# A change to a kernel

A Trainium2 kernel in raw Bass. Each change is traced through the code before it is run; then its result is given, and at the end why.

## The inputs

From the reference program:

~~~python
D_MODEL = 1024
BATCH = 1
SEQ = 512
DEPTH = 1
CHUNK = 64
N_LEFT_CHUNKS = 8
BAND = (N_LEFT_CHUNKS + 1) * CHUNK
D_MIX = D_MODEL
D_ATTN = D_MIX // 2
HEAD_DIM = 64
N_HEADS = D_ATTN // HEAD_DIM
D_POOL = D_MIX - D_ATTN
POOL_WINDOWS = (2, 4, 8, 16)
N_POOL_GROUPS = len(POOL_WINDOWS)
POOL_GROUP_DIM = D_POOL // N_POOL_GROUPS
REL_CLIP = 128
N_REL = 2 * REL_CLIP + 1
D_FF = 2816
D_IN = 3 * D_ATTN + D_POOL
EPS = 1e-6
NEG_INF = -1e30
N_DIFF_HEADS = 4
DIFF_HEAD_DIM = 64
DIFF_V_DIM = 2 * DIFF_HEAD_DIM
DIFF_WIDTH = N_DIFF_HEADS * DIFF_V_DIM
N_MLSTM_HEADS = 4
MLSTM_QK_DIM = 64
MLSTM_V_DIM = 128
MLSTM_WIDTH = N_MLSTM_HEADS * MLSTM_V_DIM
MIX_WIDTH = DIFF_WIDTH + MLSTM_WIDTH
CONV_WIDTH = 4
Q_BLOCK = 128
D_FF_2 = 4 * D_MODEL
ROPE_THETA = 10000.0
IN_WIDTH = sum(IN_SIZES)
IN_OFFSETS = tuple(int(o) for o in np.cumsum(IN_SIZES)[:-1])
CONV_CH = 2 * N_MLSTM_HEADS * MLSTM_QK_DIM
_drawn_inputs = setup_inputs
def setup_inputs(seed=0):
    out = dict(first_inputs(seed))
    for name, value in second_inputs(seed + 1).items():
        if name != "x":
            out[name + "_2"] = value
    return out
def setup_inputs(seed=0):
    import zlib
    import numpy as np
    out = dict(_drawn_inputs(seed))
    spreads = {}
    factors = {'q_norm': 4.405, 'k_norm': 4.821, 'conv_b_2': 8.0, 'b_igate_2': 8.0, 'lambda_k2_2': 6.17}
    for name, (base, spread) in spreads.items():
        noise = np.random.default_rng([zlib.crc32(name.encode()), seed]).standard_normal(out[name].shape)
        drawn = base * np.exp(spread * noise) if base else spread * noise
        out[name] = __import__('jax').numpy.asarray(drawn.astype(out[name].dtype))
    for name, factor in factors.items():
        out[name] = (out[name] * factor).astype(out[name].dtype)
    return out
~~~

## The kernel

This version passes the check below. Parts that the changes do not touch are left out, as marked.

~~~python
from contextlib import ExitStack
import numpy as np
import concourse.bass as bass
from concourse import mybir
ALU = mybir.AluOpType
ACT = mybir.ActivationFunctionType
F32 = mybir.dt.float32
F32R = mybir.dt.float32r
P = 128
S = 512
TT = S // P
D = 1024
DT = D // P
# ... lines 14 to 18 left out
HEADS = 8
DH = 4
MH = 4
# ... lines 22 to 24 left out
MV = 130
WSLOTS = 6
RING = 4
BANKS = 4
AHEAD = 2
C_IDENT, C_FLIP, C_SWAP, C_HSUM, C_ONES, C_MASKT, C_CAUSAL = (128 * i for i in range(7))
# ... lines 31 to 60 left out
def numbered(sizes):
    first, n = {}, 0
    for name, size in sizes:
        first[name] = n
        n += size
    return first, n
FT = FF // P
FT2 = FF2 // P
BLK, NBLK = numbered([
# ... lines 70 to 83 stand in the diff
GEN, _ = numbered([("f1", 8), ("m1", 8), ("f2", 8), ("m2", 8), ("f3", 8)])
SQ, _ = numbered([("f1", 8), ("m1", 8), ("f2", 8), ("m2", 16), ("post1", 8), ("f3", 8), ("post2", 8)])
# ... lines 86 to 89 left out
def build(nc, t):
    with ExitStack() as ctx:
        def sb(name, shape, dt=F32, stack=ctx):
# ... lines 93 to 99 stand in the diff
            with ExitStack() as s:
                over.append(sb(f"region{r}_f32", [P, 16, S], F32, s))
            part.append(sb(f"region{r}", [P, 16 if r < 2 else 18, S], F32R))
        w_raw, w_low = [], []
        for r in range(RING):
            with ExitStack() as s:
# ... lines 106 to 111 left out
        rstd = sb("rstd", [P, S])
# ... lines 113 to 117 left out
        r_col = sb("r_col", [P, 4 * TT])
        eps_col = sb("eps_col", [P, 1])
        head_std = sb("head_std", [P, TT * 2 * HEADS])
        head_rstd = sb("head_rstd", [P, TT * 2 * HEADS])
# ... lines 122 to 131 left out
        diff_gain = sb("diff_gain", [P, 1])
        mlstm_gain = sb("mlstm_gain", [P, MH])
# ... lines 134 to 152 left out
                bias = sb("bias", [P, 2, S], F32, s2)
# ... lines 154 to 156 left out
        with ExitStack() as s:
            max_rows = sb("max_rows", [36, S], F32R, s)
            rstd_rows = sb("rstd_rows", [36, S], F32R, s)
# ... lines 160 to 162 left out
            floor_col = sb("floor_col", [P, TT, MH], F32, s)
# ... lines 164 to 166 left out
            with ExitStack() as s2:
# ... lines 168 to 170 left out
                rope_s = sb("rope_s", [P, 2, S], F32, s2)
            with ExitStack() as s2:
                d_s = sb("d_s", [P, 2, S], F32, s2)
                d_p = sb("d_p", [P, 6, S], F32, s2)
                d_mask = sq_sum[:, 0, :]
                d_min = sb("d_min", [P, 32], F32, s2)
                d_sum = sb("d_sum", [P, 32], F32, s2)
                d_rec = sb("d_rec", [P, 32], F32, s2)
                d_lam = sb("d_lam", [P, 16], F32, s2)
# ... lines 180 to 188 stand in the diff
        x_tok = over[2][:, 0:8, :].rearrange("p a b -> p (a b)").rearrange("p (t d) -> p t d", t=TT)
        qk_raw = over[2][:, 8:16, :]
# ... lines 191 to 199 stand in the diff
            return turned[:, low, first:first + step * q + 1:step, :]
        def turned_keys(h, k, low):
            first = 6 * k + 1 if h % 2 == 0 else 5 * (3 - k)
            return turned[:, low, first:first + TT - k, :].rearrange("p b n -> p (b n)")
        flat2 = part[2][:].rearrange("p a b -> p (a b)")
        mv_hi = flat2[:, 0:TT * MH * MV].rearrange("p (k h c) -> p k h c", k=TT, h=MH)
        mv_lo = flat2[:, TT * MH * MV:TT * MH * MV + TT * S].rearrange("p (k n) -> p k n", k=TT)
# ... lines 207 to 215 stand in the diff
        ident_in, const_in = sem("ident_in"), sem("const_in")
        small_in, rel_in, toep_in = sem("small_in"), sem("rel_in"), [sem("toep_in0"), sem("toep_in1")]
        rel_padded, rel_stored = sem("rel_padded"), sem("rel_stored")
        consts_made, small_made = sem("consts_made"), sem("small_made")
        w_hi, w_lo, w_used = sem("w_hi"), sem("w_lo"), sem("w_used")
        acc_ready, acc_free = sem("acc_ready"), sem("acc_free")
        x_new, xt_hi, xt_lo = sem("x_new"), sem("xt_hi"), sem("xt_lo")
        sq_ready, sq_added = sem("sq_ready"), sem("sq_added")
# ... lines 224 to 226 left out
        ev_hi = sem("ev_hi")
# ... lines 228 to 235 left out
        CI = lambda c, n=P, rows=P: const[0:rows, c:c + n]
        def split3(pe, out, a_hi, a_lo, b_hi, b_lo, start, stop, new_block=False):
            mm = pe.matmul(out, a_hi, b_hi, start=start, stop=False)
            if new_block:
                mm.then_inc(w_used, 1)
            pe.matmul(out, a_hi, b_lo, start=False, stop=False)
            return pe.matmul(out, a_lo, b_hi, start=False, stop=stop)
# ... lines 243 to 248 left out
        def block_ready(pe, b, it=None, step=0):
            pe.wait_ge(w_lo, b + 1 if it is None else it * step + (b + 1))
# ... lines 251 to 256 left out
        def w_tiles(b, width=P):
            hi, lo = w_high[b % RING], w_low[b % RING]
            return (hi[:].rearrange("p (k n) -> p k n", n=width), lo[:].rearrange("p (k n) -> p k n", n=width))
        def fetch(sp, b, src, it=None, step=0, width=P):
# ... lines 261 to 303 left out
        def sp_rows(sp, name, m, col0):
            for j in range(4):
                fetch(sp, BLK[name] + j, w_dram[m][:, 2 * j:2 * j + 2, col0:col0 + S], width=S)
        out_stored, x_spilled, x_returned, y_final = sem("out_stored"), sem("x_spilled"), sem("x_returned"), sem("out_tile_ready")
        x_spill = [nc.dram_tensor(f"x_spill{i}", [P, DT, S], F32).ap() for i in range(2)]
        rel_pad_dram = nc.dram_tensor("rel_padded_rows", [HEADS, 384], F32).ap()
# ... lines 310 to 313 left out
        e_rturned, e_rows_hi, e_rows_lo = sem("d_rstd_turned"), sem("d_rows_hi"), sem("d_rows_lo")
# ... lines 315 to 320 left out
        x_scaled = sem("x_scaled")
        g_abs, g_exp, g_ln, g_rows, g_turn, g_cols = (sem(n) for n in (
            "gate_abs", "gate_exp", "gate_ln", "gate_rows_ready", "gate_turned", "gate_cols_ready"))
        rope_in_sem = sem("rope_tables_in")
        rows_filled = sem("rows_filled")
        r_perm, r_cos = sem("rope_swapped"), sem("rope_cos_ready")
        r_full, r_hi, r_lo = sem("rope_ready"), sem("rope_hi"), sem("rope_lo")
        e_score, e_biased, e_exp, e_prob, e_turned, e_thi, e_tlo, e_out, e_sq, e_copied, e_stat, e_std, e_rec, e_bc, e_full, e_hi, e_lo = (
# ... lines 329 to 336 stand in the diff
                                    "num_copied", "variance_ready", "std_ready", "num_scaled", "num_turned",
# ... lines 338 to 340 left out
        def _(sp):
            sp.dma_start(const[:, 0:P], t["const"][:, 0:P]).then_inc(ident_in, 16)
            for c in range(4):
                cols = slice(2 * P * c, 2 * P * (c + 1))
# ... lines 345 to 365 left out
            with nc.allow_non_contiguous_dma("eight columns of w_in_2"):
                sp.dma_start(gw[:, :, 0:MH], w_dram["w_in_2"][:, :, 3072:3076]).then_inc(landed[b % RING], 16)
                sp.dma_start(gw[:, :, 32:32 + MH], w_dram["w_in_2"][:, :, 3076:3080]).then_inc(gate_in, 16)
# ... lines 369 to 376 stand in the diff
            sp_up(sp, "f3_up1", ("w_up_2",), HALF, HALF)
# ... lines 378 to 385 left out
        def _(act):
# ... lines 387 to 557 left out
            def turned_hi(u, ready, done, out_sem):
                h, q = divmod(u, TT)
                act.wait_ge(ready, u + 1)
                if h >= 2:
                    act.wait_ge(out_sem, h - 1)
                act.copy(turned_unit(h, q, 0),
                         bank[6 + u % 2][:, 0:(q + 1) * P].rearrange("p (k n) -> p k n", n=P)).then_inc(done, 1)
# ... lines 565 to 624 left out
            for i in range(TT):
                act.wait_ge(acc_ready, RES["dv"] + i + 1)
                act.activation(part[2][:, i, :], bank[(RES["dv"] + i) % BANKS][:], ACT.Identity,
                               scale=r_col[:, TT + i:TT + i + 1]).then_inc(ev_hi, 1)
            def d_expo(u):
                n = (u // 2 % TT + 1) * P
                act.wait_ge(e_biased, u + 1)
                if u >= 6:
                    act.wait_ge(e_turned, u // 2 - 2)
                act.activation(d_p[:, u % 6, 0:n], d_s[:, u % 2, 0:n], ACT.Exp, scale=-1.0,
                               bias=d_min[:, u:u + 1], accum_out=d_sum[:, u:u + 1]).then_inc(e_exp, 1)
            def d_square(h):
                act.wait_ge(e_out, h + 1)
# ... lines 638 to 677 stand in the diff
                if u >= 3:
# ... lines 679 to 688 stand in the diff
            def m_squares(h, half):
                act.wait_ge(m_ncp, 2 * h + half + 1)
                for j in (2 * half, 2 * half + 1):
                    i = TT * h + j
                    if i >= 8:
# ... lines 694 to 714 stand in the diff
                if n > 0:
                    split_hi(BLK["out2"] + n + AHEAD)
                act.wait_ge(acc_free, RES["out2"] + n + 1)
                square(SQ["post1"] + n, mixed[:, n, :])
            split_hi(BLK["f3_up0"] + 2)
# ... lines 720 to 742 left out
        def _(dve):
            chained = [0]
            def link(ins):
                chained[0] += 1
                ins.then_inc(v1, 1)
                dve.wait_ge(v1, chained[0])
            def split_lo(b, it=None, step=0):
                if it is None:
                    if b >= NBLK:
                        return
                    dve.wait_ge(w_hi, b + 1)
                else:
                    dve.wait_ge(w_hi, it * step + (b + 1))
                for piece in block_parts(b, it):
                    last = dve.tensor_tensor(piece(w_low[b % RING]), piece(w_raw[b % RING]), piece(w_high[b % RING]).bitcast(F32),
                                             ALU.subtract)
                last.then_inc(w_lo, 1)
            def result(r):
                dve.wait_ge(acc_ready, r + 1)
                return bank[r % BANKS]
# ... lines 763 to 840 left out
            def small_products():
                dve.wait_ge(small_in, 16 * len(SMALL))
                for i in range(2):
                    last = dve.tensor_tensor(lam_pr[0:64, i:i + 1], lam_in[0:64, 2 * i:2 * i + 1],
                                             lam_in[0:64, 2 * i + 1:2 * i + 2], ALU.mult)
                last.then_inc(lam_made, 1)
# ... lines 847 to 852 stand in the diff
                link(dve.tensor_scalar(neg_lam[:], neg_lam[:], -LAM_INIT, None, ALU.add))
# ... lines 854 to 933 left out
            def turned_lo(u, hi_sem, lo_sem):
                h, q = divmod(u, TT)
                dve.wait_ge(hi_sem, u + 1)
                dve.tensor_tensor(turned_unit(h, q, 1),
                                  bank[6 + u % 2][:, 0:(q + 1) * P].rearrange("p (k n) -> p k n", n=P),
                                  turned_unit(h, q, 0).bitcast(F32), ALU.subtract).then_inc(lo_sem, 1)
# ... lines 940 to 1049 left out
            def d_min_of(u):
                n = (u // 2 % TT + 1) * P
                dve.wait_ge(e_score, u + 1)
                if u >= 2:
                    dve.wait_ge(e_exp, u - 1)
                dve.tensor_tensor_reduce(out=d_s[:, u % 2, 0:n], in0=bank[4 + u % 2][:, 0:n],
                                         in1=d_mask[:, S - n:S], scale=1.0, scalar=3e38, op0=ALU.add,
                                         op1=ALU.min, accum_out=d_min[:, u:u + 1]).then_inc(e_biased, 1)
            def d_combine(w):
                n = (w % TT + 1) * P
                p0, p1 = d_p[:, 2 * w % 6, 0:n], d_p[:, 2 * w % 6 + 1, 0:n]
                dve.wait_ge(e_exp, 2 * w + 2)
                link(dve.reciprocal(d_rec[:, 2 * w:2 * w + 2], d_sum[:, 2 * w:2 * w + 2]))
                link(dve.tensor_scalar(d_lam[:, w % 16:w % 16 + 1], d_rec[:, 2 * w + 1:2 * w + 2], neg_lam[:], None, ALU.mult))
                link(dve.tensor_scalar(p0, p0, d_rec[:, 2 * w:2 * w + 1], None, ALU.mult))
                dve.scalar_tensor_tensor(p0, p1, d_lam[:, w % 16:w % 16 + 1], p0, ALU.mult, ALU.add).then_inc(e_prob, 1)
            def d_copy(h):
                dve.wait_ge(e_sq, h + 1)
                dve.tensor_copy(o_diff[:, h, :], bank[h % 2][:]).then_inc(e_copied, 1)
            def convolve(i):
                o, y = c_acc[:, i, :], mqk_raw[:, i, :]
                link(dve.tensor_scalar(o, y, conv_w[:, CONV - 1, i:i + 1], conv_b[:, i:i + 1], ALU.mult, ALU.add))
                for back in range(1, CONV):
                    ins = dve.scalar_tensor_tensor(o[:, back:], y[:, 0:S - back], conv_w[:, CONV - 1 - back, i:i + 1], o[:, back:], ALU.mult, ALU.add)
# ... lines 1074 to 1132 stand in the diff
                n = S - u % TT * P
                dve.wait_ge(m_exp, u + 1)
                dve.wait_ge(m_score, u + 1)
                dve.tensor_tensor(m_e[:, u % 3, 0:n], m_e[:, u % 3, 0:n], bank[4 + u % 2][:, 0:n], ALU.mult).then_inc(m_prod, 1)
            def m_low(u):
                dve.wait_ge(m_phi, u + 1)
                dve.tensor_tensor(weight_lo(u), m_e[:, u % 3, 0:S - u % TT * P], weight_hi(u).bitcast(F32), ALU.subtract).then_inc(m_plo, 1)
# ... lines 1140 to 1146 stand in the diff
                if u < MH * TT:
# ... lines 1148 to 1155 stand in the diff
            den, floor = num[:, :, P], floor_col[:].rearrange("p t h -> p h t")
            dve.wait_ge(m_floor, 1)
            dve.wait_ge(m_ncp, 2 * MH)
            per_head = lambda a: a.rearrange("p (h t) -> p h t", h=MH)
            link(dve.scalar_tensor_tensor(per_head(m_dn[:]), per_head(den), -1.0, floor, ALU.mult, ALU.max))
# ... lines 1161 to 1163 left out
            dve.scalar_tensor_tensor(m_dn[:], m_dn[:], EPS, m_ss[:], ALU.mult, ALU.add).then_inc(m_var, 1)
            dve.wait_ge(m_std, 1)
            link(dve.reciprocal(m_fac[:], m_dn[:]))
            def m_scale(h):
                if h >= 2:
                    dve.wait_ge(m_turned, h - 1)
                dve.tensor_tensor(m_tok[:, h % 2, :, :], num[:, TT * h:TT * (h + 1), 0:P],
                                  m_fac[:, TT * h:TT * (h + 1)].rearrange("p (t a) -> p t a", a=1).broadcast_to([P, TT, P]),
# ... lines 1172 to 1185 stand in the diff
                    m_scale(h + 1)
                m_gated(h)
# ... lines 1188 to 1190 left out
            for n in range(DT):
                if n > 0:
                    split_lo(BLK["out2"] + n + AHEAD)
                acc = result(RES["out2"] + n)
# ... lines 1195 to 1222 left out
            def link(ins):
                stepped[0] += 1
                ins.then_inc(pool_step, 1)
                pool.wait_ge(pool_step, stepped[0])
# ... lines 1227 to 1272 left out
        def _(pe):
            def parts(region, k):
                return part[region][:, k, :], part[region][:, 8 + k, :]
            def finish(mm):
                mm.then_inc(acc_ready, 1)
# ... lines 1278 to 1405 left out
            def turn_rstd(dst, n, ready, done):
                pe.wait_ge(ready, 1)
                for t_ in range(TT):
                    mm = pe.transpose(dst[0:n, t_ * P:(t_ + 1) * P], head_rstd[:, n * t_:n * (t_ + 1)], CI(C_IDENT))
                mm.then_inc(done, 1)
# ... lines 1411 to 1511 left out
            finish(tile(BLK["gate"], RES["gate"], x_in2, need=lambda k: pe.wait_ge(xt_lo, GEN["m2"] + k + 1), m=36))
# ... lines 1513 to 1535 left out
            def d_scores(u):
                w, c = divmod(u, 2)
                h, q = divmod(w, TT)
                n, rows_ = (q + 1) * P, slice(64 * c, 64 * c + 64)
# ... lines 1540 to 1543 left out
            def head_sums(dst, h, squares):
                for t_ in range(TT):
                    mm = pe.matmul(dst[:, MH * t_ + h:MH * t_ + h + 1], squares[:, t_ * P:(t_ + 1) * P], const[:, C_ONES:C_ONES + 1],
                                   start=True, stop=True)
                return mm
            def spread4(dst, h, rows):
                return pe.matmul(dst[:], select4[:, P * h:P * (h + 1)], rows[:], start=True, stop=True)
# ... lines 1551 to 1556 stand in the diff
                if w < 4 * DH:
                    d_scores(2 * w)
# ... lines 1559 to 1624 stand in the diff
                return (part[1][:, 4 + k, :], part[1][:, 12 + k, :]) if k < 4 else (part[0][:, k - 4, :], part[0][:, 4 + k, :])
            def mix2_in(k):
                if k < 4:
                    pe.wait_ge(e_lo, k + 1)
                else:
                    pe.wait_ge(m_lo, k - 3)
            def m_turn(h):
                pe.wait_ge(m_scaled, h + 1)
                if h == 0:
                    pe.wait_ge(m_prod, MH * TT)
                if h >= 2:
                    pe.wait_ge(m_norm, h - 1)
                for t_ in range(TT):
                    mm = pe.transpose(bank[4 + h % 2][:, t_ * P:(t_ + 1) * P], m_tok[:, h % 2, t_, :], CI(C_IDENT))
# ... lines 1639 to 1644 stand in the diff
                    m_turn(k - 2)
            for k in range(4, DT):
                if k < 6:
                    m_turn(k - 2)
                side_by_side("out2", 3, k, mix2, mix2_in)
# ... lines 1650 to 1652 left out
            src = lambda k: parts(1, k)
# ... lines 1654 to 1683 left out
~~~

## The check

Each version is built for the chip and then run in the instruction-level simulator with its race detector on. The run must end, and the outputs must be finite and agree with the reference within bounds. A version can fail by a data race, a semaphore race, a deadlock, NaN or inf, wrong values, a read of memory that it has not written, or a refusal by the build. The simulator fills memory that was never written with NaN and refuses most reads of bytes that still belong to an earlier tile. The race detector takes semaphore waits and drains, with what follows from them, as order. Queue order serves between TensorE's matmuls and transposes, except in the row-tile case below; on another engine it does not order a compute instruction's write after an earlier compute instruction's read, whatever the distance. It also counts as data races, when nothing orders them, two engines on one PSUM bank and 32-partition quadrant, reads included; two matmuls from different row tiles of one tiling mode into one bank and quadrant; and two Pool instructions in which different Q7 cores both read or both write the same 16 partitions, the cores being counted from each operand's start partition. A wait on an engine's compute instruction covers its earlier compute instructions. Most reads of SBUF or PSUM bytes last written under another tensor's name are refused, padding included.

## Change 1, to the kernel above

~~~diff
--- before.py
+++ after.py
@@ -70,14 +70,14 @@
     ("f1_up0", 2 * HALF), ("f1_dn0", 2 * DT), ("f1_up1", 2 * (FT - HALF)), ("f1_dn1", DT),
     ("qk", 8), ("v", 4), ("u", 4), ("poolw", 1), ("out1", 8),
     ("f2_up0", 2 * HALF), ("f2_dn0", 2 * DT), ("f2_up1", 2 * (FT - HALF)), ("f2_dn1", DT),
-    ("gate", 1), ("dqk", 8), ("dv", 4), ("mqk", 4), ("mo", 4), ("mv", 4), ("out2", 8),
+    ("gate", 1), ("dqk", 8), ("dv", 4), ("mqk", 4), ("mv", 4), ("mo", 4), ("out2", 8),
     ("f3_up0", HALF), ("f3_dn0", 2 * DT), ("f3_up1", HALF), ("f3_dn1", 2 * DT)])
 RES, NRES = numbered([
     ("input", 8),
     ("f1_up0", 2 * HALF), ("f1_dn0", DT), ("f1_up1", 2 * (FT - HALF)), ("f1_dn1", DT),
     ("qk", 8), ("v", 4), ("u", 4), ("poolw", 4), ("out1", 8),
     ("f2_up0", 2 * HALF), ("f2_dn0", DT), ("f2_up1", 2 * (FT - HALF)), ("f2_dn1", DT),
-    ("gate", 1), ("dqk", 8), ("dv", 4), ("mqk", 4), ("mo", 4), ("mv", 4), ("out2", 8),
+    ("gate", 1), ("dqk", 8), ("dv", 4), ("mqk", 4), ("mv", 4), ("mo", 4), ("out2", 8),
     ("f3_up0", HALF), ("f3_dn0", DT), ("f3_up1", HALF), ("f3_dn1", DT), ("final", 8)])
 HID, NHID = numbered([("f1_up0", HALF), ("f1_up1", FT - HALF), ("f2_up0", HALF), ("f2_up1", FT - HALF),
                       ("f3_up0", HALF), ("f3_up1", HALF)])
@@ -93,7 +93,9 @@
             return stack.enter_context(nc.sbuf_tensor(name, shape, dt))
         def sem(name):
             return ctx.enter_context(nc.semaphore(name))
-        x = sb("x", [P, DT, S])
+        with ExitStack() as s:
+            x = sb("x", [P, DT, S], F32, s)
+        x_low = sb("x_low", [P, DT, S], F32R)
         part = []
         over = []
         for r in range(3):
@@ -180,9 +182,9 @@
                 d_full = d_s
                 c_acc = sb("c_acc", [P, 4, S], F32, s2)
             with ExitStack() as s2:
-                m_num = sb("m_num", [P, MH, 2, 2 * MV], F32, s2)
                 m_e = sb("m_e", [P, 3, S], F32, s2)
                 m_dm = sb("m_dm", [P, 2, TT, P], F32, s2)
+                m_num = sb("m_num", [P, MH, 2, 2 * MV], F32, s2)
                 m_tok = sb("m_tok", [P, 2, TT, P], F32, s2)
                 m_sqs = sq[:].rearrange("p a (b n) -> p (a b) n", n=P)
                 m_full = m_e
@@ -191,9 +193,10 @@
         mixed = over[2][:, 0:8, :]
         x_back = over[1][:, 0:8, :]
         out_tok = over[0][:, 0:8, :].rearrange("p a b -> p (a b)").rearrange("p (t d) -> p t d", t=TT)
-        o_diff = over[1][:, 0:4, :]
+        o_diff = over[1][:, 4:8, :]
         mqk_raw = x[:, 0:4, :]
-        sig = x[:, 4:8, :]
+        gate_o = x[:, 0:4, :]
+        mv_raw = x[:, 4:8, :]
         turned = part[2][:, 8:18, :].rearrange("p a b -> p (a b)").rearrange("p (s b n) -> p s b n", s=2, n=P)
         def turned_unit(h, q, low):
             first, step = (q + 1, 5) if h % 2 == 0 else (15 - 5 * q, 6)
@@ -207,9 +210,11 @@
         def weight_hi(u):
             return part[2][:, 9 + u % WSLOTS, 0:S - u % TT * P]
         def weight_lo(u):
-            return part[0][:, (4, 5, 6, 7, 12, 13)[u % WSLOTS], 0:S - u % TT * P]
+            slot = u % WSLOTS
+            whole = part[2][:, 15 + slot, :] if slot < 3 else x_low[:, 2 + slot, :]
+            return whole[:, 0:S - u % TT * P]
         def num_bank(h, j):
-            return ((6, 7), (0, 1))[h % 2][j // 2]
+            return (6, 7, 1)[(2 * h + j // 2) % 3]
         bank = [ctx.enter_context(nc.psum_tensor(f"bank{i}", [P, S], F32)) for i in range(8)]
         landed = [sem(f"landed{r}") for r in range(RING)]
         x_in = [sem(f"x_in{c}") for c in range(4)]
@@ -329,8 +334,9 @@
             sem("d_" + n) for n in ("scores_ready", "scores_masked", "exp_ready", "probs_ready", "probs_turned",
                                     "turned_hi", "turned_lo", "out_ready", "sq_ready", "out_copied", "stat_added",
                                     "std_ready", "rstd_ready", "bc_ready", "normed", "normed_hi", "normed_lo"))
-        c_sum, c_act, c_hi, c_lo, mo_z, mo_sig = (sem(n) for n in (
-            "conv_ready", "conv_silu", "conv_hi", "conv_lo", "gate_o_ready", "gate_o_sigmoid"))
+        c_sum, c_tanh, c_act, c_hi, c_lo, mo_tanh = (sem(n) for n in (
+            "conv_ready", "conv_tanh", "conv_silu", "conv_hi", "conv_lo", "gate_o_tanh"))
+        mv_hi_ready, mv_lo_ready = sem("mv_hi_ready"), sem("mv_lo_ready")
         m_bc, m_score, m_diag, m_exp, m_prod, m_phi, m_plo, m_pv, m_floor, m_nsq, m_ncp, m_var, m_std, m_scaled, m_turned, m_norm, m_hi, m_lo = (
             sem("m_" + n) for n in ("rows_spread", "scores_ready", "diag_ready", "exp_ready", "weights_ready",
                                     "weights_hi", "weights_lo", "values_added", "floor_ready", "num_sq_ready",
@@ -369,8 +375,8 @@
             sp_cols(sp, "dqk", "w_in_2", 8, 0)
             sp_rows(sp, "dv", "w_in_2", 1024)
             sp_cols(sp, "mqk", "w_in_2", 4, 1536)
+            sp_rows(sp, "mv", "w_in_2", 2048)
             sp_cols(sp, "mo", "w_in_2", 4, 2560)
-            sp_rows(sp, "mv", "w_in_2", 2048)
             sp_cols(sp, "out2", "w_out_2", 8, 0)
             sp_up(sp, "f3_up0", ("w_up_2",), 0, HALF)
             sp_down(sp, "f3_dn0", "w_down_2", 0, HALF)
@@ -638,40 +644,6 @@
                 if h >= 2:
                     act.wait_ge(e_stat, h - 1)
                 act.activation(sq[:, h % 2, :], bank[h % 2][:], ACT.Square).then_inc(e_sq, 1)
-            for w in range(4 * DH + 8):
-                if w < 4 * DH:
-                    if w % 2 == 0:
-                        split_hi(BLK["mqk"] + w // 2 + AHEAD)
-                    d_expo(2 * w)
-                    d_expo(2 * w + 1)
-                if 2 <= w < 4 * DH + 2:
-                    turned_hi(w - 2, e_turned, e_thi, e_out)
-                if w >= 11 and (w - 11) % TT == 0:
-                    d_square((w - 11) // TT)
-            act.wait_ge(e_stat, DH)
-            act.activation(head_std[:, 0:TT * DH], bank[2][:, 0:TT * DH], ACT.Sqrt, scale=1.0 / P, bias=eps_col[:]).then_inc(e_std, 1)
-            for i in range(2):
-                split_hi(BLK["mv"] + i + AHEAD)
-            for i in range(4):
-                act.wait_ge(c_sum, i + 1)
-                act.activation(c_acc[:, i, :], c_acc[:, i, :], ACT.Silu).then_inc(c_act, 1)
-            act.wait_ge(e_rturned, 1)
-            act.copy(rstd_rows[0:DH, :], bank[6][0:DH, :]).then_inc(e_rows_hi, 1)
-            for i in range(4):
-                act.wait_ge(c_act, i + 1)
-                act.activation(part[1][:, 8 + i, :], c_acc[:, i, :], ACT.Copy, scale=0.125 if i < 2 else 1.0).then_inc(c_hi, 1)
-            act.wait_ge(acc_free, RES["mo"] + 4)
-            for i in range(4):
-                act.activation(sig[:, i, :], sig[:, i, :], ACT.Sigmoid).then_inc(mo_sig, 1)
-            for h in range(DH):
-                act.wait_ge(e_full, h + 1)
-                act.copy(part[1][:, 4 + h, :], d_full[:, h % 2, :]).then_inc(e_hi, 1)
-            for i in range(TT):
-                act.wait_ge(acc_ready, RES["mv"] + i + 1)
-                act.activation(mv_hi[:, i, :, 0:P], bank[(RES["mv"] + i) % BANKS][:].rearrange("p (h c) -> p h c", h=MH), ACT.Identity,
-                               scale=r_col[:, TT + i:TT + i + 1]).then_inc(ev_hi, 1)
-            act.wait_ge(g_cols, 1)
-            act.activation(floor_col[:], comb_col, ACT.Exp, scale=-1.0).then_inc(m_floor, 1)
             def m_expo(u):
                 h, k = divmod(u, TT)
                 act.wait_ge(m_diag, h + 1)
@@ -679,10 +651,51 @@
                     act.wait_ge(m_plo, u - 2)
                 last = act.activation(m_e[:, u % 3, 0:P], m_dm[:, h % 2, k, :], ACT.Exp, bias=a_col[:, k, h:h + 1])
                 if k < TT - 1:
-                    last = act.activation(m_e[:, u % 3, P:S - k * P], bank[2 + h % 2][:, (k + 1) * P:], ACT.Exp, bias=a_col[:, k, h:h + 1])
+                    last = act.activation(m_e[:, u % 3, P:S - k * P], bank[0][:, (k + 1) * P:], ACT.Exp, bias=a_col[:, k, h:h + 1])
                 last.then_inc(m_exp, 1)
+            def conv_hi(i):
+                act.wait_ge(c_act, i + 1)
+                act.wait_ge(e_score, 8 * (i + 1))
+                act.activation(part[1][:, 8 + i, :], c_acc[:, i, :], ACT.Copy, scale=0.0625 if i < 2 else 0.5).then_inc(c_hi, 1)
+            def value_hi(k):
+                if k == 0:
+                    act.wait_ge(e_out, DH)
+                act.wait_ge(acc_free, RES["mv"] + k + 1)
+                act.copy(mv_hi[:, k, :, 0:P], mv_raw[:, k, :].rearrange("p (h c) -> p h c", h=MH)).then_inc(mv_hi_ready, 1)
+            for w in range(4 * DH + 8):
+                if w in (0, 2, 4, 6, 8):
+                    split_hi(BLK["mqk"] + w // 2 + AHEAD)
+                if w < 4 * DH:
+                    d_expo(2 * w)
+                    d_expo(2 * w + 1)
+                if w == 9:
+                    split_hi(BLK["mv"] + 3)
+                if 2 <= w < 4 * DH + 2:
+                    turned_hi(w - 2, e_turned, e_thi, e_out)
+                if 10 <= w < 14:
+                    act.wait_ge(c_sum, w - 9)
+                    act.activation(mqk_raw[:, w - 10, :], c_acc[:, w - 10, :], ACT.Tanh, scale=0.5).then_inc(c_tanh, 1)
+                if w in (13, 14, 15, 17):
+                    conv_hi((13, 14, 15, 17).index(w))
+                if w == 20:
+                    act.wait_ge(g_cols, 1)
+                    act.activation(floor_col[:], comb_col, ACT.Exp, scale=-1.0).then_inc(m_floor, 1)
+                    split_hi(BLK["mo"])
+                if w == 21:
+                    split_hi(BLK["mo"] + 1)
+                if w == 22:
+                    m_expo(0)
+                if w == 4 * DH + 7:
+                    value_hi(0)
+                if w >= 11 and (w - 11) % TT == 0:
+                    d_square((w - 11) // TT)
+            value_hi(1)
+            act.wait_ge(e_stat, DH)
+            act.activation(head_std[:, 0:TT * DH], bank[2][:, 0:TT * DH], ACT.Sqrt, scale=1.0 / P, bias=eps_col[:]).then_inc(e_std, 1)
             def m_high(u):
                 act.wait_ge(m_prod, u + 1)
+                if u == 0:
+                    act.wait_ge(e_out, DH)
                 if u >= WSLOTS:
                     act.wait_ge(m_pv, (u - WSLOTS) // TT * TT + TT)
                 act.copy(weight_hi(u), m_e[:, u % 3, 0:S - u % TT * P]).then_inc(m_phi, 1)
@@ -694,21 +707,35 @@
                         act.wait_ge(m_nsq, i - 7)
                     act.activation(m_sqs[:, i % 8, :], m_num[:, h, half, j % 2 * MV:j % 2 * MV + P], ACT.Square, scale=float(P) ** -0.5,
                                    accum_out=m_ss[:, i:i + 1]).then_inc(m_nsq, 1)
-            m_expo(0)
+            def gate_tanh(i):
+                act.wait_ge(acc_free, RES["mo"] + i + 1)
+                act.activation(gate_o[:, i, :], gate_o[:, i, :], ACT.Tanh, scale=0.5).then_inc(mo_tanh, 1)
+            def d_normed_hi(h):
+                act.wait_ge(e_full, h + 1)
+                act.copy(part[1][:, 4 + h, :], d_full[:, h % 2, :]).then_inc(e_hi, 1)
             for u in range(MH * TT + 5):
                 if u + 1 < MH * TT:
                     m_expo(u + 1)
+                if u < 2:
+                    value_hi(u + 2)
                 if u < MH * TT:
                     m_high(u)
-                if u in (3, 6, 9):
-                    split_hi(BLK["out2"] + u // 3 - 1)
+                if u == 3:
+                    act.wait_ge(e_rturned, 1)
+                    act.copy(rstd_rows[0:DH, :], bank[2][0:DH, :]).then_inc(e_rows_hi, 1)
+                if u in (2, 6, 9, 12, 15):
+                    split_hi(BLK["mo"] + 2 + (2, 6, 9, 12, 15).index(u))
+                if u in (6, 8, 10, 12):
+                    d_normed_hi(u // 2 - 3)
+                if u in (5, 9, 13, 17):
+                    gate_tanh(u // 4 - 1)
                 if u >= 5 and u % 2 == 1 and (u - 5) // 2 < 2 * MH:
                     m_squares(*divmod((u - 5) // 2, 2))
             act.wait_ge(m_var, 1)
             act.activation(m_dn[:], m_dn[:], ACT.Sqrt).then_inc(m_std, 1)
             for h in range(MH):
                 act.wait_ge(m_norm, h + 1)
-                act.copy(part[0][:, h, :], m_full[:, h % 2, :]).then_inc(m_hi, 1)
+                act.activation(part[0][:, h, :], m_full[:, h % 2, :], ACT.Identity, scale=mlstm_gain[:, h:h + 1]).then_inc(m_hi, 1)
             act.wait_ge(x_spilled, 16)
             act.dma_start(x[:], x_spill[0]).then_inc(x_returned, 16)
             for n in range(DT):
@@ -847,6 +874,7 @@
                 link(dve.tensor_scalar(qk_gain[:, 0:1], qk_gain[:, 0:1], -0.125, None, ALU.mult))
                 link(dve.tensor_scalar(far[:], far[:], -1.0, None, ALU.mult))
                 link(dve.tensor_scalar(diff_gain[:], diff_gain[:], 1.0 - LAM_INIT, None, ALU.mult))
+                link(dve.tensor_scalar(mlstm_gain[:], mlstm_gain[:], 0.5, None, ALU.mult))
             def lam_finish():
                 dve.wait_ge(ev_hi, 2)
                 link(dve.tensor_tensor(neg_lam[:], lam_ex[:, 1:2], lam_ex[:, 0:1], ALU.subtract))
@@ -1074,59 +1102,11 @@
                     if back < CONV - 1:
                         link(ins)
                 ins.then_inc(c_sum, 1)
-            dve.wait_ge(x_spilled, 16)
-            for w in range(4 * DH + 8):
-                if w < 4 * DH:
-                    d_min_of(2 * w)
-                    d_min_of(2 * w + 1)
-                    if w % 2 == 0:
-                        split_lo(BLK["mqk"] + w // 2 + AHEAD)
-                if 1 <= w <= 4 * DH:
-                    d_combine(w - 1)
-                if 3 <= w < 4 * DH + 3:
-                    turned_lo(w - 3, e_thi, e_tlo)
-                if w >= 11 and (w - 11) % TT == 0:
-                    d_copy((w - 11) // TT)
-                if (w < 4 * DH - 2 and w % 2 == 1) or w == 4 * DH + 2:
-                    i = min(w // 2, 7)
-                    dve.wait_ge(acc_ready, RES["mqk"] + i + 1)
-                    dve.tensor_tensor(x[:, i, :], bank[3][:], rstd[:], ALU.mult).then_inc(acc_free, 1)
-                if w in (2, 4, 6, 8):
-                    dve.wait_ge(acc_free, RES["mqk"] + w // 2)
-                    convolve(w // 2 - 1)
-            dve.wait_ge(e_std, 1)
-            dve.reciprocal(head_rstd[:, 0:TT * DH], head_std[:, 0:TT * DH]).then_inc(e_rec, 1)
-            for i in range(2):
-                split_lo(BLK["mv"] + i + AHEAD)
-            def rstd_rows_lo(src, hi_sem, lo_sem):
-                dve.wait_ge(hi_sem, 1)
-                dve.tensor_tensor(rstd_rows[32:32 + MH, :], src[0:MH, :], rstd_rows[0:MH, :].bitcast(F32), ALU.subtract).then_inc(lo_sem, 1)
-            rstd_rows_lo(bank[6], e_rows_hi, e_rows_lo)
-            for h in range(DH):
-                dve.wait_ge(e_bc, h + 1)
-                if h >= 2:
-                    dve.wait_ge(e_lo, h - 1)
-                dve.scalar_tensor_tensor(d_full[:, h % 2, :], o_diff[:, h, :], diff_gain[:], bank[4 + h % 2][:],
-                                         ALU.mult, ALU.mult).then_inc(e_full, 1)
-                dve.wait_ge(e_hi, h + 1)
-                dve.tensor_tensor(part[1][:, 12 + h, :], d_full[:, h % 2, :], part[1][:, 4 + h, :].bitcast(F32),
-                                  ALU.subtract).then_inc(e_lo, 1)
-            for i in range(4):
-                dve.wait_ge(c_hi, i + 1)
-                dve.scalar_tensor_tensor(part[1][:, i, :], c_acc[:, i, :], 0.125 if i < 2 else 1.0,
-                                         part[1][:, 8 + i, :].bitcast(F32), ALU.mult, ALU.subtract).then_inc(c_lo, 1)
-            for i in range(TT):
-                acc = result(RES["mv"] + i)
-                if i == 0:
-                    dve.memset(mv_hi[:, :, :, P:MV].bitcast(F32), 1.0)
-                dve.wait_ge(ev_hi, 2 + TT + 4 + TT + i + 1)
-                dve.scalar_tensor_tensor(mv_lo[:, i, :].rearrange("p (h c) -> p h c", h=MH), acc[:].rearrange("p (h c) -> p h c", h=MH),
-                                         r_col[:, TT + i:TT + i + 1], mv_hi[:, i, :, 0:P].bitcast(F32), ALU.mult, ALU.subtract).then_inc(acc_free, 1)
             def m_diag_of(h):
                 dve.wait_ge(m_bc, h + 1)
                 if h >= 2:
                     dve.wait_ge(m_exp, TT * (h - 1))
-                dve.tensor_tensor(m_dm[:, h % 2, :, :], bank[2 + h % 2][:].rearrange("p (k n) -> p k n", n=P),
+                dve.tensor_tensor(m_dm[:, h % 2, :, :], bank[0][:].rearrange("p (k n) -> p k n", n=P),
                                   const[:, C_MASKT:C_MASKT + P].rearrange("p (a n) -> p a n", a=1).broadcast_to([P, TT, P]),
                                   ALU.add).then_inc(m_diag, 1)
             def m_weigh(u):
@@ -1140,7 +1120,66 @@
             def m_copy(h, half):
                 dve.wait_ge(m_pv, TT * h + 2 * half + 2)
                 dve.tensor_copy(m_num[:, h, half, :], bank[num_bank(h, 2 * half)][:, 0:2 * MV]).then_inc(m_ncp, 1)
-            m_diag_of(0)
+            def conv_silu(i):
+                dve.wait_ge(c_tanh, i + 1)
+                dve.scalar_tensor_tensor(c_acc[:, i, :], mqk_raw[:, i, :], 1.0, c_acc[:, i, :], ALU.add, ALU.mult).then_inc(c_act, 1)
+            def conv_lo(i):
+                dve.wait_ge(c_hi, i + 1)
+                dve.scalar_tensor_tensor(part[1][:, i, :], c_acc[:, i, :], 0.0625 if i < 2 else 0.5,
+                                         part[1][:, 8 + i, :].bitcast(F32), ALU.mult, ALU.subtract).then_inc(c_lo, 1)
+            def value_raw(k):
+                dve.wait_ge(acc_ready, RES["mv"] + k + 1)
+                dve.tensor_scalar(mv_raw[:, k, :], bank[3][:], r_col[:, TT + k:TT + k + 1], None, ALU.mult).then_inc(acc_free, 1)
+            def value_lo(k):
+                dve.wait_ge(mv_hi_ready, k + 1)
+                dve.tensor_tensor(mv_lo[:, k, :].rearrange("p (h c) -> p h c", h=MH), mv_raw[:, k, :].rearrange("p (h c) -> p h c", h=MH),
+                                  mv_hi[:, k, :, 0:P].bitcast(F32), ALU.subtract).then_inc(mv_lo_ready, 1)
+            dve.wait_ge(x_spilled, 16)
+            for w in range(4 * DH + 8):
+                if w < 4 * DH:
+                    d_min_of(2 * w)
+                    d_min_of(2 * w + 1)
+                if w in (0, 2, 4, 6, 8):
+                    split_lo(BLK["mqk"] + w // 2 + AHEAD)
+                if 1 <= w <= 4 * DH:
+                    d_combine(w - 1)
+                if w == 9:
+                    split_lo(BLK["mv"] + 3)
+                if 3 <= w < 4 * DH + 3:
+                    turned_lo(w - 3, e_thi, e_tlo)
+                if w >= 11 and (w - 11) % TT == 0:
+                    d_copy((w - 11) // TT)
+                if w in (1, 3, 5, 7):
+                    i = w // 2
+                    dve.wait_ge(acc_ready, RES["mqk"] + i + 1)
+                    dve.tensor_tensor(mqk_raw[:, i, :], bank[3][:], rstd[:], ALU.mult).then_inc(acc_free, 1)
+                if w in (2, 4, 6, 8):
+                    dve.wait_ge(acc_free, RES["mqk"] + w // 2)
+                    convolve(w // 2 - 1)
+                if w in (11, 13, 14, 20):
+                    value_raw((11, 13, 14, 20).index(w))
+                if 11 <= w < 15:
+                    conv_silu(w - 11)
+                if w in (15, 16, 17, 18):
+                    conv_lo(w - 15)
+                if w == 21:
+                    m_diag_of(0)
+                    split_lo(BLK["mo"])
+                if w == 22:
+                    split_lo(BLK["mo"] + 1)
+            dve.wait_ge(e_out, DH)
+            dve.memset(mv_hi[:, :, :, P:MV].bitcast(F32), 1.0)
+            value_lo(0)
+            def d_normed(h):
+                dve.wait_ge(e_bc, h + 1)
+                if h >= 2:
+                    dve.wait_ge(e_lo, h - 1)
+                dve.scalar_tensor_tensor(d_full[:, h % 2, :], o_diff[:, h, :], diff_gain[:], bank[2][:],
+                                         ALU.mult, ALU.mult).then_inc(e_full, 1)
+            def d_normed_lo(h):
+                dve.wait_ge(e_hi, h + 1)
+                dve.tensor_tensor(part[1][:, 12 + h, :], d_full[:, h % 2, :], part[1][:, 4 + h, :].bitcast(F32),
+                                  ALU.subtract).then_inc(e_lo, 1)
             for u in range(MH * TT + 4):
                 if u + 1 < MH * TT and u % TT == TT - 1:
                     m_diag_of(u // TT + 1)
@@ -1148,8 +1187,24 @@
                     m_weigh(u)
                 if 1 <= u <= MH * TT:
                     m_low(u - 1)
-                if u in (3, 6, 9):
-                    split_lo(BLK["out2"] + u // 3 - 1)
+                if u < 3:
+                    value_lo(u + 1)
+                if u == 1:
+                    dve.wait_ge(e_std, 1)
+                    dve.reciprocal(head_rstd[:, 0:TT * DH], head_std[:, 0:TT * DH]).then_inc(e_rec, 1)
+                if u == 4:
+                    dve.wait_ge(e_rows_hi, 1)
+                    dve.tensor_tensor(rstd_rows[32:32 + MH, :], bank[2][0:MH, :], rstd_rows[0:MH, :].bitcast(F32), ALU.subtract).then_inc(e_rows_lo, 1)
+                if u in (3, 6, 9, 12, 15):
+                    split_lo(BLK["mo"] + 2 + u // 3 - 1)
+                if u in (4, 8, 12, 16):
+                    i = u // 4 - 1
+                    dve.wait_ge(acc_ready, RES["mo"] + i + 1)
+                    dve.tensor_tensor(gate_o[:, i, :], bank[3][:], rstd[:], ALU.mult).then_inc(acc_free, 1)
+                if u in (6, 8, 10, 12):
+                    d_normed(u // 2 - 3)
+                if u in (7, 9, 11, 13):
+                    d_normed_lo(u // 2 - 3)
                 if u >= 4 and u % 2 == 0 and (u - 4) // 2 < 2 * MH:
                     m_copy(*divmod((u - 4) // 2, 2))
             num = m_num[:].rearrange("p h a (b c) -> p (h a b) c", c=MV)
@@ -1172,14 +1227,15 @@
                                   ALU.mult).then_inc(m_scaled, 1)
             def m_gated(h):
                 dve.wait_ge(m_turned, h + 1)
-                dve.wait_ge(mo_sig, h + 1)
+                dve.wait_ge(mo_tanh, h + 1)
                 if h >= 2:
                     dve.wait_ge(m_lo, h - 1)
-                dve.scalar_tensor_tensor(m_full[:, h % 2, :], bank[4 + h % 2][:], mlstm_gain[:, h:h + 1], sig[:, h, :],
-                                         ALU.mult, ALU.mult).then_inc(m_norm, 1)
+                dve.scalar_tensor_tensor(m_full[:, h % 2, :], gate_o[:, h, :], 1.0, bank[4 + h % 2][:],
+                                         ALU.add, ALU.mult).then_inc(m_norm, 1)
             def m_gated_lo(h):
                 dve.wait_ge(m_hi, h + 1)
-                dve.tensor_tensor(part[0][:, 8 + h, :], m_full[:, h % 2, :], part[0][:, h, :].bitcast(F32), ALU.subtract).then_inc(m_lo, 1)
+                dve.scalar_tensor_tensor(part[0][:, 8 + h, :], m_full[:, h % 2, :], mlstm_gain[:, h:h + 1],
+                                         part[0][:, h, :].bitcast(F32), ALU.mult, ALU.subtract).then_inc(m_lo, 1)
             m_scale(0)
             for h in range(MH):
                 if h + 1 < MH:
@@ -1551,6 +1607,63 @@
             def d_stat(h):
                 pe.wait_ge(e_sq, h + 1)
                 head_sums(bank[2], h, sq[:, h % 2, :]).then_inc(e_stat, 1)
+            def m_spread_max(h):
+                if h == 0:
+                    pe.wait_ge(e_copied, 3)
+                else:
+                    pe.wait_ge(m_exp, TT * h)
+                spread4(bank[0], h, max_rows).then_inc(m_bc, 1)
+            def m_scores(u):
+                h, k = divmod(u, TT)
+                rows_ = slice(64 * (h % 2), 64 * (h % 2) + 64)
+                qt, kt = h // 2, 2 + h // 2
+                if u == 0:
+                    pe.wait_ge(e_biased, 8 * DH)
+                    pe.wait_ge(c_lo, 3)
+                if u == 2 * TT:
+                    pe.wait_ge(c_lo, 4)
+                if u >= 2:
+                    pe.wait_ge(m_prod, u - 1)
+                split3(pe, bank[4 + u % 2][:, 0:S - k * P], part[1][rows_, 8 + kt, k * P:(k + 1) * P], part[1][rows_, kt, k * P:(k + 1) * P],
+                       part[1][rows_, 8 + qt, k * P:], part[1][rows_, qt, k * P:], True, True).then_inc(m_score, 1)
+            def m_values(u):
+                h, j = divmod(u, TT)
+                pe.wait_ge(m_plo, u + 1)
+                if h == 0:
+                    pe.wait_ge(mv_lo_ready, j + 1)
+                if j % 2 == 0:
+                    half = 2 * h + j // 2
+                    if half == 2:
+                        pe.wait_ge(e_copied, DH)
+                    if half >= 3:
+                        pe.wait_ge(m_ncp, half - 2)
+                out = bank[num_bank(h, j)][:, j % 2 * MV:(j % 2 + 1) * MV]
+                for k in range(j + 1):
+                    cols = slice((j - k) * P, (j - k + 1) * P)
+                    w_hi_k, w_lo_k = weight_hi(TT * h + k)[:, cols], weight_lo(TT * h + k)[:, cols]
+                    pe.matmul(out, w_hi_k, mv_hi[:, k, h, :], start=(k == 0), stop=False)
+                    pe.matmul(out[:, 0:P], w_hi_k, mv_lo[:, k, P * h:P * (h + 1)], start=False, stop=False)
+                    mm = pe.matmul(out, w_lo_k, mv_hi[:, k, h, :], start=False, stop=(k == j))
+                mm.then_inc(m_pv, 1)
+            def side_values(name, first, last, region):
+                for step in range(first, last):
+                    i, k = divmod(step, DT)
+                    j, kk = divmod(k, 2)
+                    if k == 0:
+                        pe.wait_ge(acc_free, RES[name] + i)
+                    if i == 0 and kk == 0:
+                        block_ready(pe, BLK[name] + j)
+                    hi, lo = w_tiles(BLK[name] + j, S)
+                    x_hi, x_lo = parts(region, k)
+                    mm = split3(pe, bank[3][:], x_hi[:, i * P:(i + 1) * P], x_lo[:, i * P:(i + 1) * P], hi[:, kk, :], lo[:, kk, :],
+                                k == 0, k == DT - 1, (i == 0 and k == 0) or (i == TT - 1 and kk == 0 and j > 0))
+                    if k == DT - 1:
+                        finish(mm)
+            fill = [0, 4, 8, 12, 16, 20, 24, 28, 32, 35, 38, 43, 47, 52, 56, 56, 56, 58, 60, 62, 64, 64, 64, 64, 64]
+            def d_fill(w):
+                a, b = fill[w], fill[w + 1]
+                side_steps("mqk", min(a, 32), min(b, 32), x_in2)
+                side_values("mv", max(a, 32) - 32, max(b, 32) - 32, 0)
             pe.wait_ge(r_lo, 8)
             pe.wait_ge(g_cols, 1)
             for w in range(4 * DH + 8):
@@ -1559,66 +1672,34 @@
                     d_scores(2 * w + 1)
                     if w == 0:
                         pe.wait_ge(acc_free, RES["dv"] + TT)
-                    if w % 2 == 1 and w < 4 * DH - 2:
-                        side_steps("mqk", 4 * w, 4 * w + 4, x_in2)
+                    if w % 2 == 1:
+                        d_fill(w)
                 if 7 <= w < 4 * DH + 7:
                     h, k = divmod(w - 7, TT)
                     weigh_values(h, k, P * h, e_tlo, e_out, e_copied)
                 if 2 <= w < 4 * DH + 2:
                     turn_probs(w - 2, d_p[:, 2 * (w - 2) % 6, :], e_prob, e_tlo, e_turned)
-                if w < 4 * DH - 2 and w % 2 == 0:
-                    side_steps("mqk", 4 * w, 4 * w + 4, x_in2)
-                if w in (4 * DH, 4 * DH + 1):
-                    side_steps("mqk", 4 * (w - 2), 4 * (w - 2) + 4, x_in2)
+                if w % 2 == 0 or w >= 4 * DH:
+                    d_fill(w)
                 if w >= 12 and (w - 12) % TT == 0:
                     d_stat((w - 12) // TT)
+                if w == 20:
+                    m_spread_max(0)
             d_stat(DH - 1)
-            pe.wait_ge(e_copied, DH)
-            pe.wait_ge(e_std, 1)
-            def after_mv(k):
-                if k == 1:
-                    turn_rstd(bank[6], DH, e_rec, e_rturned)
-                if k == 3:
-                    pe.wait_ge(e_rows_lo, 1)
-                for h in ((), (), (), (0, 1), (2,), (3,), (), ())[k]:
-                    if h >= 2:
-                        pe.wait_ge(e_full, h - 1)
-                    spread4(bank[4 + h % 2], h, rstd_rows).then_inc(e_bc, 1)
-            values("mv", 0, after_mv)
-            def m_spread_max(h):
-                if h >= 2:
-                    pe.wait_ge(m_exp, TT * (h - 1))
-                spread4(bank[2 + h % 2], h, max_rows).then_inc(m_bc, 1)
-            def m_scores(u):
-                h, k = divmod(u, TT)
-                rows_ = slice(64 * (h % 2), 64 * (h % 2) + 64)
-                qt, kt = h // 2, 2 + h // 2
-                if u >= 2:
-                    pe.wait_ge(m_prod, u - 1)
-                split3(pe, bank[4 + u % 2][:, 0:S - k * P], part[1][rows_, 8 + kt, k * P:(k + 1) * P], part[1][rows_, kt, k * P:(k + 1) * P],
-                       part[1][rows_, 8 + qt, k * P:], part[1][rows_, qt, k * P:], True, True).then_inc(m_score, 1)
-            def m_values(u):
-                h, j = divmod(u, TT)
-                pe.wait_ge(m_plo, u + 1)
-                if h >= 2 and j % 2 == 0:
-                    pe.wait_ge(m_ncp, 2 * (h - 2) + j // 2 + 1)
-                out = bank[num_bank(h, j)][:, j % 2 * MV:(j % 2 + 1) * MV]
-                for k in range(j + 1):
-                    cols = slice((j - k) * P, (j - k + 1) * P)
-                    w_hi_k, w_lo_k = weight_hi(TT * h + k)[:, cols], weight_lo(TT * h + k)[:, cols]
-                    pe.matmul(out, w_hi_k, mv_hi[:, k, h, :], start=(k == 0), stop=False)
-                    pe.matmul(out[:, 0:P], w_hi_k, mv_lo[:, k, P * h:P * (h + 1)], start=False, stop=False)
-                    mm = pe.matmul(out, w_lo_k, mv_hi[:, k, h, :], start=False, stop=(k == j))
-                mm.then_inc(m_pv, 1)
-            pe.wait_ge(acc_free, RES["mv"] + TT)
-            pe.wait_ge(c_lo, 4)
-            pe.wait_ge(e_full, DH)
-            m_spread_max(0)
             for u in range(MH * TT + 2):
                 if u < MH * TT:
+                    if u % TT == TT - 1 and u // TT + 1 < MH:
+                        m_spread_max(u // TT + 1)
                     m_scores(u)
-                    if u % TT == 1 and u // TT + 1 < MH:
-                        m_spread_max(u // TT + 1)
+                    side_steps("mo", 2 * u, 2 * u + 2, x_in2)
+                    if u == 3:
+                        turn_rstd(bank[2], DH, e_rec, e_rturned)
+                    if u in (5, 7, 9, 11):
+                        h = u // 2 - 2
+                        pe.wait_ge(e_rows_lo, 1)
+                        if h >= 1:
+                            pe.wait_ge(e_full, h)
+                        spread4(bank[2], h, rstd_rows).then_inc(e_bc, 1)
                 if 2 <= u < MH * TT + 2:
                     m_values(u - 2)
             def mix2(k):
@@ -1639,6 +1720,7 @@
                 mm.then_inc(m_turned, 1)
             pe.wait_ge(m_ncp, 2 * MH)
             pe.wait_ge(m_exp, TT * MH)
+            pe.wait_ge(e_full, DH)
             for k in range(4):
                 side_by_side("out2", 3, k, mix2, mix2_in)
                 if k >= 2:
~~~

### Trace

**Step 1, inventory.**
- BLK, RES and SP: mv now comes before mo.
- x gets an F32R twin, x_low. m_num moves after m_e and m_dm.
- o_diff moves to over[1] 4:8. gate_o is x 0:4 and mv_raw is x 4:8. weight_lo uses part[2] 15..17 and x_low 5..7. num_bank rotates over banks 6, 7, 1.
- Semaphores: c_tanh, mo_tanh, mv_hi_ready and mv_lo_ready replace mo_z and mo_sig.
- ACT: silu and sigmoid become tanh, and splits, conv_hi and value_hi go into the w loop. m_expo reads bank 0. Normed rows, gates and mo splits go into the u loop.
- DVE: mlstm_gain is halved. value_raw, conv_silu and conv_lo go into the w loop, d_normed into the u loop, and m_gated is rewritten.
- PE: the `fill` table, d_fill and side_values are new. m_spread_max uses bank 0, mo steps go into the u loop, and rstd rows use bank 2.

**Step 2, block order.** Does each engine split blocks in one order? ACT at w = 0, 2, 4, 6, 8 takes mqk+2 to mqk+6, the last being mv+2. It takes mv+3 at w=9, mo at 20, mo+1 at 21, then mo+2 to mo+6 at u = 2, 6, 9, 12, 15. DVE takes mqk+2 to mqk+6, mv+3 at w=9, mo at 21, mo+1 at 22, then `BLK["mo"] + 2 + u // 3 - 1`, which is mo+2 to mo+6. mo+6 is out2+2, and the out2 loop resumes at n=1 with out2+3. The sequences agree, and SP fetches mqk, mv, mo.

**Step 3, ring release.** mv+3 shares its slot with mqk+3. side_values increments w_used at i=0, k=0 and three times in row 3, four increments for four blocks. The first comes in d_fill(8), before `split_hi(BLK["mv"] + 3)` at w=9. The fetch body is left out. No count mismatch shows.

**Step 4, aliases of x.** Can m_low overwrite mv_raw too early? Unit 3 is the first to use x_low[:, 5], and DVE issues m_low(3) at u=4. value_lo(3) was issued at u=2. Its predecessor's completion is covered through m_low(3)'s wait on m_phi, itself after m_prod 4, an increment by an engine instruction later than value_lo(3). ACT's value_hi(3) comes at its u=1, before m_high(3). The x_low write is therefore ordered.

**Step 5, o_diff.** d_copy(h) writes over[1] slot 4+h after e_sq h+1, which follows e_out h+1 on the PE. The scores of head h precede that. d_normed reads the slot, and the ACT write of part[1][4+h] waits e_full h+1. That order holds.

**Step 6, the side product for mqk.** `side_steps("mqk", min(a, 32), min(b, 32), x_in2)` does four steps per w from 0 to 7. Result 0 ends at step 7, in d_fill(1). DVE drains it at w=1, after d_min_of(2) and d_min_of(3). Odd w on the PE runs d_scores(2) and d_scores(3) first, then the fill. Step 8 comes in d_fill(2), so bank 3 is drained by a DVE trip no later than the PE's own. Result 3 is drained at DVE w=7, before mv step 0 in d_fill(8).

**Step 7, the side product for mv.** Is bank 3 drained in time here as well? Indexing the table gives fill[8]=32, fill[9]=35, fill[10]=38, fill[11]=43, fill[12]=47, fill[13]=52, fill[14]=56.
- d_fill(8): mv steps 0 to 2.
- d_fill(9): steps 3 to 5.
- d_fill(10): `range(38 - 32, 43 - 32)`, steps 6 to 10.

In d_fill(10), step 7 has k=7 and runs `finish(mm)`, raising acc_ready for mv result 0. Step 8 has i=1, k=0 and runs `pe.wait_ge(acc_free, RES[name] + i)`, RES["mv"]+1. Only value_raw(0) supplies that count: `dve.tensor_scalar(mv_raw[:, k, :], bank[3][:], ...).then_inc(acc_free, 1)`. value_hi uses the same convention, waiting RES["mv"] + k + 1 for result k.

**Step 8, where value_raw(0) stands.** `if w in (11, 13, 14, 20): value_raw(...)` places it in DVE trip w=11. That trip begins with d_min_of(22), whose line is `dve.wait_ge(e_score, u + 1)`, so e_score must reach 23. d_scores(22) is issued on the PE at w=11, at the head of that trip. The PE is still inside w=10, since even trips run d_fill after weigh_values and turn_probs. d_scores(20) and d_scores(21) have given e_score 22 at most.

**Step 9, can anything break the cycle?** The PE waits for acc_free from DVE w=11. DVE waits for e_score 23 from PE w=11. DVE's waits stand in its own instruction stream, so value_raw(0) cannot pass d_min_of(22). No other printed line increments acc_free for mv, and the mqk results are all counted in RES["mv"]. The body of d_scores is partly left out, but d_min_of's `u + 1`, conv_hi's `8 * (i + 1)` and the single call per u give one increment per unit. The cycle closes on every schedule.

**Step 10, the same pattern again.** d_fill(12) covers 47 to 51, steps 15 to 19. Step 16 waits RES["mv"]+2, which value_raw(1) gives at DVE w=13, behind d_min_of(26) and its scores from PE w=13. It would stop there too. Step 24 falls in d_fill(16), with value_raw(2) at w=14, which is fine.

**Step 11, faults before that point.** Before w=10 the new work is the mv splits and mv steps 0 to 5. ACT's first tanh, at w=10, overwrites mqk_raw 0 after c_sum 1, whose chained DVE instructions have read it. That is ordered. weigh_values uses banks 0 and 1, the turns 6 and 7, the scores 4 and 5, and the side product 3, with no new overlap.

**Step 12, operand legality.** ACT scale=mlstm_gain[:, h:h+1] is a [P,1] pointer, which ScalarE accepts. m_gated has one PSUM tensor input, bank[4 + h % 2]. Both are legal. x_low is F32R and the same size as x, so space hardly changes.

**Step 13, weighing.** The forecast is that the PE stops at mv step 8 in trip w=10 while DVE stops at d_min_of(22), each holding the other's increment. This is certain on any schedule, and nothing found earlier competes with it. The later bank 0, bank 2 and num_bank changes would not be reached.

Verdict before the run: it deadlocks (chance of passing: 4 in 100).

### Result

The version deadlocked.

~~~text
DeadlockException: Deadlock detected!
simulate(): machine quiescent with 40 timeline(s) still parked — deadlock:
  core 0 I-1841: parked on SemWait { wait: SyncWait { sync_type: semaphore, id: 198, ant_name: Some("d_scores_masked"), wait_mode: sem_ge_imm, wait_value: Some(23), wait_reg: None }, receive_overhead_ns: 4 }
  core 0 I-4117: parked on SemWait { wait: SyncWait { sync_type: semaphore, id: 197, ant_name: Some("d_scores_ready"), wait_mode: sem_ge_imm, wait_value: Some(23), wait_reg: None }, receive_overhead_ns: 11 }
  core 0 I-460: parked on SemWait { wait: SyncWait { sync_type: semaphore, id: 120, ant_name: Some("w_used"), wait_mode: sem_ge_imm, wait_value: Some(179), wait_reg: None }, receive_overhead_ns: 0 }
  core 0 I-5070: parked on SemWait { wait: SyncWait { sync_type: semaphore, id: 150, ant_name: Some("x_returned"), wait_mode: sem_ge_imm, wait_value: Some(16), wait_reg: None }, receive_overhead_ns: 8 }
  core 0 I-8483: parked on SemWait { wait: SyncWait { sync_type: semaphore, id: 122, ant_name: Some("acc_free"), wait_mode: sem_ge_imm, wait_value: Some(174), wait_reg: None }, receive_overhead_ns: 29 }
[cut]
~~~

## Trying a fix

Steps 7 to 10 found it: `d_scores_ready` 23 is DVE's `d_min_of(22)`, `acc_free` 174 is RES["mv"]+1. Results 0 and 1 need draining at w=10 and 12; later `fill` steps would meet `d_copy(0)`. Separately, `d_full = d_s` shares bytes with the live `m_e`; idle `m_tok` can hold it.

~~~diff
--- before.py
+++ after.py
@@ -180,5 +180,4 @@
                 d_rec = sb("d_rec", [P, 32], F32, s2)
                 d_lam = sb("d_lam", [P, 16], F32, s2)
-                d_full = d_s
                 c_acc = sb("c_acc", [P, 4, S], F32, s2)
             with ExitStack() as s2:
@@ -189,4 +188,5 @@
                 m_sqs = sq[:].rearrange("p a (b n) -> p (a b) n", n=P)
                 m_full = m_e
+                d_full = m_tok[:].rearrange("p a b n -> p a (b n)")
         x_tok = over[2][:, 0:8, :].rearrange("p a b -> p (a b)").rearrange("p (t d) -> p t d", t=TT)
         qk_raw = over[2][:, 8:16, :]
@@ -1157,6 +1157,6 @@
                     dve.wait_ge(acc_free, RES["mqk"] + w // 2)
                     convolve(w // 2 - 1)
-                if w in (11, 13, 14, 20):
-                    value_raw((11, 13, 14, 20).index(w))
+                if w in (10, 12, 14, 20):
+                    value_raw((10, 12, 14, 20).index(w))
                 if 11 <= w < 15:
                     conv_silu(w - 11)
~~~

At w=10 and 12 DVE's drain follows scores the PE has already issued, and no `d_copy` stands before it, so steps 8 and 16 proceed. `m_tok` is first written by `m_scale`, after every `d_full` reader, and the `c_acc` bytes beneath it are finished by u=6. No allocation or semaphore count changes. The remaining risk is a hidden wait in `weigh_values`, `turn_probs` or `side_steps`, or another fault in the unreached second loop. Chance of passing: 77 in 100.

The patched version passed the check.

The run confirms that draining at w=10 and 12 ends the stop; `d_full` in `m_tok` passed with it, not tested alone, nor was it run on a chip. The patch cures the cycle and keeps the change; DVE now waits in the trip that makes results 0 and 1. "no `d_copy` stands before it": `d_copy(0)` at w=11 precedes the w=12 drain, harmlessly. "later `fill` steps would meet `d_copy(0)`" holds for steps moved to w=11, not w=12.

## Why change 1 failed

The rule comes from the code: a wait holds its engine's later instructions, so a drain must not stand behind a wait that the stalled engine has yet to serve. In the older kernel the mv results were made and drained after the score loop, with no `e_score` left to wait for. On a chip these waits are equally unsatisfiable, which the Trainium skill's page on debugging hangs lists as a cause of hangs.

The trace in hindsight. The forecast was right, by the real cause. Steps 7 to 9 decided it: steps 6 to 10 in `d_fill(10)`, the wait at step 8, and `value_raw(0)` behind `d_min_of(22)`. The parked values settle step 9's doubt over the cut body of `d_scores`.

Step 10's second stop, step 16 in `d_fill(12)` against `value_raw(1)` at w=13, is real in the code, but no run reached it. The patched version drains result 1 at w=12.

Steps 3, 6 and 11 leaned on cut bodies: fetch, `side_steps` and `weigh_values`. The trace did not examine `d_full = d_s`. By the order of the allocations that memory likely overlaps `m_e`, which is live when `d_normed` writes at u=6. No run showed this fault, and the patched version moves `d_full` to `m_tok`.

To carry over. When side matmuls are spread over a loop by a step table, find the trip in which each result ends and the next begins, and check that no wait ahead of the drain on the other engine needs, directly or through a third engine, work that the first engine issues after its own wait for that drain. Such work can stand later in the same trip.
